# A change to a kernel

A Trainium2 kernel in Tile. Each change is traced through the code before it is run; then its result is given, and at the end why.

## The inputs

From the reference program:

~~~python
D_MODEL = 2048
BATCH = 1
SEQ = 256
DEPTH = 1
GDN_HEADS = 8
GDN_HEAD_DIM = 128
GDN_WIDTH = GDN_HEADS * GDN_HEAD_DIM
GDN_CONV = 4
GDN_CHUNK = 64
MOBA_HEADS = 8
MOBA_HEAD_DIM = 128
MOBA_WIDTH = MOBA_HEADS * MOBA_HEAD_DIM
MOBA_BLOCK = 256
MOBA_TOPK = 3
MOBA_QBLOCK = 64
ROPE_THETA = 500000.0
ROPE_DIM = MOBA_HEAD_DIM // 4
D_FF = 5632
FFN_CONV = 3
NORM_EPS = 1e-6
NEG_INF = -1e30
IN_SPLITS = (3 * GDN_WIDTH, GDN_HEADS, GDN_HEADS, GDN_WIDTH, 3 * MOBA_WIDTH, D_MODEL, D_MODEL)
IN_DIM = sum(IN_SPLITS)
kernel_name = "hybrid_gdn_moba_convffn"
_drawn_inputs = setup_inputs
def setup_inputs(seed: int = 0) -> dict:
    key = jax.random.key(seed)
    ks = jax.random.split(key, 20)
    f32 = jnp.float32
    L = DEPTH
    def nrm(k, shape, scale):
        return jax.random.normal(k, shape, f32) * scale
    x = nrm(ks[0], (BATCH, SEQ, D_MODEL), 1.0)
    positions = jnp.broadcast_to(jnp.arange(SEQ, dtype=jnp.int32), (BATCH, SEQ))
    ln1 = 1.0 + nrm(ks[1], (L, D_MODEL), 0.02)
    w_in = nrm(ks[2], (L, D_MODEL, IN_DIM), D_MODEL ** -0.5)
    gdn_conv = nrm(ks[3], (L, GDN_CONV, 3 * GDN_WIDTH), GDN_CONV ** -0.5)
    gdn_a_log = jnp.log(jax.random.uniform(ks[4], (L, GDN_HEADS), f32, 1.0, 16.0))
    dt = jnp.exp(jax.random.uniform(ks[5], (L, GDN_HEADS), f32, math.log(1e-3), math.log(1e-1)))
    gdn_dt_bias = dt + jnp.log(-jnp.expm1(-dt))
    gdn_norm = 1.0 + nrm(ks[6], (L, GDN_HEAD_DIM), 0.02)
    w_branch_a = nrm(ks[7], (L, GDN_WIDTH, D_MODEL), GDN_WIDTH ** -0.5)
    w_branch_b = nrm(ks[8], (L, MOBA_WIDTH, D_MODEL), MOBA_WIDTH ** -0.5)
    w_out = nrm(ks[9], (L, D_MODEL, D_MODEL), D_MODEL ** -0.5)
    ln2 = 1.0 + nrm(ks[10], (L, D_MODEL), 0.02)
    w_up = nrm(ks[11], (L, D_MODEL, 2 * D_FF), D_MODEL ** -0.5)
    ffn_conv = nrm(ks[12], (L, FFN_CONV, 2 * D_FF), FFN_CONV ** -0.5)
    ffn_conv_bias = nrm(ks[13], (L, 2 * D_FF), 0.01)
    w_down = nrm(ks[14], (L, D_FF, D_MODEL), D_FF ** -0.5)
    final_norm = 1.0 + nrm(ks[15], (D_MODEL,), 0.02)
    return {"x": x, "positions": positions, "ln1": ln1, "w_in": w_in, "gdn_conv": gdn_conv,
            "gdn_a_log": gdn_a_log, "gdn_dt_bias": gdn_dt_bias, "gdn_norm": gdn_norm,
            "w_branch_a": w_branch_a, "w_branch_b": w_branch_b, "w_out": w_out, "ln2": ln2,
            "w_up": w_up, "ffn_conv": ffn_conv, "ffn_conv_bias": ffn_conv_bias,
            "w_down": w_down, "final_norm": final_norm}
def setup_inputs(seed=0):
    import zlib
    import numpy as np
    out = dict(_drawn_inputs(seed))
    spreads = {}
    factors = {'ln1': 4.473, 'gdn_norm': 8.0, 'ln2': 13.867, 'ffn_conv_bias': 27.179, 'final_norm': 7.54}
    for name, (base, spread) in spreads.items():
        noise = np.random.default_rng([zlib.crc32(name.encode()), seed]).standard_normal(out[name].shape)
        drawn = base * np.exp(spread * noise) if base else spread * noise
        out[name] = jnp.asarray(drawn.astype(out[name].dtype))
    for name, factor in factors.items():
        out[name] = (out[name] * factor).astype(out[name].dtype)
    return out
~~~

## The kernel

This version passes the check below. Parts that the changes do not touch are left out, as marked.

~~~python
import math
from contextlib import ExitStack
from fractions import Fraction
import numpy as np
import concourse.bass as bass
import concourse.tile as tile
from concourse import mybir
from concourse._compat import with_exitstack
F32 = mybir.dt.float32
F32R = mybir.dt.float32r
I32 = mybir.dt.int32
AF = mybir.ActivationFunctionType
ALU = mybir.AluOpType
AX = mybir.AxisListType
PSUM = bass.MemoryType.PSUM
P = 128
T = 256
D = 2048
KD = D // P
H = 8
KB = H
DFF = 5632
NF = DFF // P
EPS = 1e-6
EVERY = 1700
PLACE = {"v": 8}
TURN = 48
TURNED = (11,)
KICKS = {"gate": (7,), "up": (1, 23)}
ATT_SCALE = 128 ** -0.5
CONST_FIELDS = [
    ("ident", 128), ("nm", 128), ("mb", 4 * 32), ("nm3", 3 * 128), ("invf", 1), ("rows", 160),
]
def const_array():
    c = {}
    i = np.arange(P)
    c["ident"] = np.eye(P)
    c["nm"] = np.where(i[None, :] >= i[:, None], 0.0, -1e30)
    c["mb"] = np.kron(np.eye(4), np.ones((32, 32)))
    rows = np.zeros((16, 8, 2, 80))
    for r in range(16):
        rows[:, r // 2, :, r % 2 * 32 + r] = 1.0
    c["rows"] = rows
    nm3 = np.zeros((P, 3, P))
    nm3[:, 1:, :] = np.where(i[None, :] <= i[:, None], 0.0, -1e30)[:, None, :]
    c["nm3"] = nm3
    inv = np.float32(500000.0) ** (-np.arange(16, dtype=np.float32) / np.float32(16))
    c["invf"] = np.repeat(inv, 8)
    return np.concatenate([c[n].reshape(P, -1) for n, _ in CONST_FIELDS], axis=1).astype(np.float32)
def pi_parts(scale, n):
    out = []
    two_pi = Fraction("6.283185307179586476925286766559005768394338798750211641949889")
    rest = two_pi * Fraction(scale)
    for i in range(n - 1):
        e = math.floor(math.log2(float(rest))) - 11
        q = Fraction(2) ** e
        part = (rest // q) * q
        out.append(float(part))
        rest -= part
    out.append(float(np.float32(float(rest))))
    return out
@with_exitstack
def layer_kernel(ctx: ExitStack, tc: tile.TileContext, xT, pos, cst, vec, convw, ffw, bdv,
                 w_gdn, w_bd, w_moba, w_mv, w_gate, w_ba, w_bb, w_o, w_up, w_dn, fnorm, out):
    nc = tc.nc
    pe, act, dve, pool, sp = nc.tensor, nc.scalar, nc.vector, nc.gpsimd, nc.sync
    keep = ctx.enter_context(tc.tile_pool(name="keep", bufs=1))
    wst = ExitStack()
    wpool = wst.enter_context(tc.tile_pool(name="wpool", bufs=2))
    def r3(t, b):
        return t.rearrange("p (a b) -> p a b", b=b)
    def mmg(ps, pairs, start=True, stop=True, **kw):
        n = len(pairs)
        for i, (a, b) in enumerate(pairs):
            pe.matmul(ps, a, b, start=(start and i == 0), stop=(stop and i == n - 1), **kw)
    bg = []
    def tick():
        for it in list(bg):
            if next(it, bg) is bg:
                bg.remove(it)
    spent = [0]
    def main_mm(ps, a, b, start, stop):
        pe.matmul(ps, a, b, start=start, stop=stop, skip_group_check=True)
        spent[0] += 215 if b.free_size() > T else 108
        if spent[0] >= EVERY:
            spent[0] = 0
            tick()
    def low(hi, lo, src, eng=None):
        return (eng or dve).tensor_tensor(lo, src, hi.bitcast(F32), op=ALU.subtract)
    def split(hi, lo, src):
        act.copy(hi, src)
        return low(hi, lo, src)
    def three(ah, al, bh, bl):
        return [(ah, bh), (ah, bl), (al, bh)]
    lows = []
    def fetch(src, n=2048):
        raw = wpool.tile([P, 2048], F32, name="wraw", tag="wraw", bufs=4)
        sp.dma_start(raw[:, :n], src)
        return raw
    def load_w(src, n=2048, into=None, piece=1024, raw=None, at=0):
        raw = raw or fetch(src, n)
        wh, wl = into or [wpool.tile([P, 2048 + 64], F32R, name=t, tag=t)[:, at:at + 2048] for t in ("wh", "wl")]
        for o in range(0, n, piece):
            lows.append(split(wh[:, o:o + piece], wl[:, o:o + piece], raw[:, o:o + piece]))
        return wh[:, :n], wl[:, :n]
    vc = keep.tile([P, 33], F32, name="vc")
    sp.dma_start(vc, vec)
    ln1v, ln2v, gnv = vc[:, 0:16], vc[:, 16:32], vc[:, 32:33]
    ffv = keep.tile([P, 88, 4], F32, name="ffv")
    ones = keep.tile([P, P], F32, name="ones")
    pool.memset(ones, 1.0)
    epst = keep.tile([P, 1], F32, name="epst")
    act.activation(epst, ones[:, 0:1], AF.Identity, scale=EPS)
    pst = [None, None, None]
    class Parts:
        def __init__(self, pool, kt, name, turned=0, **kw):
            self.kt = kt
            self.flat = pool.tile([P, kt * 2 * T + turned * (64 + len(TURNED) * T)], F32R, name=name, **kw)
            self.all = self.flat[:, :kt * 2 * T].rearrange("p (k s t) -> p k s t", s=2, t=T)
        def one(self, k, a, turn=False):
            if turn and a and k in TURNED:
                o = self.kt * 2 * T + TURN + TURNED.index(k) * T
                return self.flat[:, o:o + T]
            return self.all[:, k, a, :]
        def two(self, k, a):
            return self.all[:, k:k + 2, a, :]
    def psum_pools(mm, sd):
        if pst[2]:
            pst[2].close()
        pst[2] = ExitStack()
        pst[0] = pst[2].enter_context(tc.tile_pool(name="ps_mm", bufs=mm, space=PSUM, reuse_waits="tile"))
        pst[1] = pst[2].enter_context(tc.tile_pool(name="ps_sd", bufs=sd, space=PSUM, reuse_waits="tile"))
    psum_pools(3, 5)
    def mmt(name):
        return pst[0].tile([P, 2, T], F32, name=name, tag="mm")
    def sdt(name):
        return pst[1].tile([P, 512], F32, name=name, tag="sd")
    def block(ps, j, w, x, kt, k0=0, k1=None, turn=False):
        wh, wl = (r3(t, P) for t in w)
        for k in range(k0, k1 or kt):
            for w_, a in ((wh, 0), (wh, 1), (wl, 0)):
                main_mm(ps[:, j], w_[:, k, :], x.one(k, a, turn), j == k == a == 0 and w_ is wh,
                        k == kt - 1 and w_ is wl)
    def chunk(blocks, x, kt, name, raws=(None, None), piece=1024, steps=((0, 0, None), (1, 0, None)), c=None):
        ps = mmt("ps_" + name)
        ws = {}
        if kt == H:
            w = load_w(blocks, 2 * kt * P, at=24)
            ws = {j: [t[:, j * kt * P:(j + 1) * kt * P] for t in w] for j in range(2)}
        if c in KICKS.get(name, ()):
            ws[0] = load_w(blocks[0], kt * P, raw=raws[0], piece=piece, at=PLACE.get(name, 24))
            idle = sdt("kick")
            for _ in range(3):
                pe.matmul(idle[:, :P], ws[0][0][:, :P], x.one(0, 0)[:, :P], start=True, stop=True)
        for j, k0, k1 in steps:
            if j not in ws:
                ws[j] = load_w(blocks[j], kt * P, raw=raws[j], piece=piece, at=PLACE.get(name, 24))
            block(ps, j, ws[j], x, kt, k0, k1, name in ("gdn", "z", "moba"))
        return ps
    def join(dst, ps, r):
        with tc.high_priority():
            dve.tensor_tensor(dst, ps, r, op=ALU.mult)
    def scaled(xv, lnv, k, x):
        for j in range(xv.shape[1]):
            act.activation(x.one(k + j, 0), xv[:, j, :], AF.Identity, scale=lnv[:, k + j:k + j + 1])
            dve.scalar_tensor_tensor(x.one(k + j, 1), xv[:, j, :], lnv[:, k + j:k + j + 1],
                                     x.one(k + j, 0).bitcast(F32), op0=ALU.mult, op1=ALU.subtract)
    def rstd(parts, tp, name, r=None):
        ps = sdt(name)[:, :T]
        mmg(ps, [(ones, t) for t in parts])
        r = r or tp.tile([P, T], F32, name=name)
        act.activation(r, ps, AF.Sqrt, bias=epst, scale=1.0 / D)
        dve.reciprocal(r, r)
        return r
    def both(r):
        return r[:, None, :].to_broadcast([P, 2, T])
    hst = ExitStack()
    hp = hst.enter_context(tc.tile_pool(name="hp", bufs=1, side="right"))
    hc = Parts(hp, KD, "hc", 1, tag="hc")
    front = ExitStack()
    fk = front.enter_context(tc.tile_pool(name="fk", bufs=1))
    n1 = ExitStack()
    g = n1.enter_context(tc.tile_pool(name="n1", bufs=1, side="right"))
    xs = g.tile([P, KD, T], F32, name="xs")
    warm = sdt("warm")
    for i in range(10):
        pe.matmul(warm[:, :P], ones, ones, start=True, stop=True)
    wq = [wpool.tile([P, 2048], F32, name="wraw", tag="wraw", bufs=4) for _ in range(2)]
    for i in range(4):
        for b in range(2):
            h = slice(4 * i + 2 * b, 4 * i + 2 * b + 2)
            sp.dma_start(wq[b][:, 512 * i:512 * i + 512], w_gdn[b][:, 512 * i:512 * i + 512])
            sp.dma_start(xs[:, h, :], xT[:, h, :])
    ps_q0 = mmt("ps_gdn")
    for i in range(4):
        s = slice(4 * i, 4 * i + 4)
        for b in range(2):
            w = r3(wq[b], P)[:, s]
            dve.tensor_tensor(w, w, ln1v[:, s, None].to_broadcast([P, 4, P]), op=ALU.mult)
        for b in range(2):
            for k in range(4 * i, 4 * i + 4):
                pe.matmul(ps_q0[:, b], r3(wq[b], P)[:, k], xs[:, k], start=(k == b == 0), stop=(k == KD - 1),
                          skip_group_check=True)
    for i in range(4):
        scaled(xs[:, 4 * i:4 * i + 4, :], ln1v, 4 * i, hc)
    for k in TURNED:
        act.copy(hc.one(k, 1, True), hc.one(k, 1).bitcast(F32))
    raws = [fetch(w) for w in (w_gdn[2], w_gdn[3])]
    wbd = g.tile([P, KD, 16], F32, name="wbd")
    sp.dma_start(wbd, w_bd)
    bd = fk.tile([16, 2], F32, name="bd")
    sp.dma_start(bd, bdv)
    cwv = fk.tile([P, 24, 4], F32, name="cwv")
    sp.dma_start(cwv, convw)
    csize = sum(n for _, n in CONST_FIELDS)
    ct = fk.tile([P, csize], F32, name="ct")
    sp.dma_start(ct, cst)
    C, o = {}, 0
    for n, s in CONST_FIELDS:
        C[n] = ct[:, o:o + s]
        o += s
    ident, nm = C["ident"], C["nm"]
    ps_k0 = chunk([w_gdn[2], w_gdn[3]], hc, KD, "gdn", raws)
    sq = []
    for i in range(4):
        sq.append(g.tile([P, 4, T], F32, name=f"sq1_{i}"))
        act.activation(sq[i], xs[:, 4 * i:4 * i + 4, :], AF.Square)
    dve.tensor_tensor(sq[0], sq[0], sq[1], op=ALU.add)
    with tc.issue_after(lows[2].ins):
        dve.tensor_tensor(sq[2], sq[2], sq[3], op=ALU.add)
    dve.tensor_tensor(sq[0], sq[0], sq[2], op=ALU.add)
    dve.tensor_tensor(sq[0][:, 0:2], sq[0][:, 0:2], sq[0][:, 2:4], op=ALU.add)
    dve.tensor_tensor(sq[0][:, 0], sq[0][:, 0], sq[0][:, 1], op=ALU.add)
    wb2 = g.tile([P, KD, 48], F32R, name="wb2")
    pool.memset(wb2.bitcast(F32), 0.0)
    act.copy(wb2[:, :, 0:16], wbd)
    low(wb2[:, :, 0:16], wb2[:, :, 32:48], wbd)
    s = sdt("ps_bd")[:48, :T]
    mmg(s, [(wb2[:, k, :], hc.one(k, a)) for k in range(KD) for a in range(2)])
    R1 = rstd([sq[0][:, 0, :]], fk, "R1")
    R1b = both(R1)
    beta = fk.tile([16, T], F32, name="beta")
    z0 = fk.tile([16, T], F32, name="z0")
    act.copy(z0, s[32:48, :])
    dve.tensor_tensor(z0, z0, s[:16, :], op=ALU.add)
    ea = fk.tile([16, 1], F32, name="ea")
    gc = fk.tile([16, T], F32, name="gc")
    CS = fk.tile([P, 2, P], F32, name="CS")
    cols = fk.tile([P, 7, 16], F32, name="cols")
    n1.close()
    ya = fk.tile([P, H, T], F32, name="ya")
    yb = fk.tile([P, H, T], F32, name="yb")
    m_st = ExitStack()
    m = m_st.enter_context(tc.tile_pool(name="m", bufs=2, reuse_waits="tile"))
    gdn_st = ExitStack()
    dr = gdn_st.enter_context(tc.tile_pool(name="dr", bufs=2, space=bass.MemoryType.DRAM))
    g = gdn_st.enter_context(tc.tile_pool(name="g", bufs=2, side="right", reuse_waits="tile"))
    def rotary():
        posi = m.tile([P, 32], I32, name="posi", tag="pT_")
        sp.dma_start(posi, pos)
        ang = m.tile([P, 32], F32, name="ang", tag="s_")
        dve.tensor_copy(ang, posi)
        dve.tensor_scalar(ang, ang, C["invf"], None, op0=ALU.mult)
        qn = m.tile([P, 32], F32, name="qn", tag="s_")
        MAGIC = 1.5 * 2 ** 23
        def turns(src, scale):
            dve.tensor_scalar(qn, src, 1.0 / (2 * math.pi * scale), MAGIC, op0=ALU.mult, op1=ALU.add)
            dve.tensor_scalar(qn, qn, -MAGIC, None, op0=ALU.add)
        def less(dst, part):
            dve.scalar_tensor_tensor(dst, qn, -part, dst, op0=ALU.mult, op1=ALU.add)
        lo1 = m.tile([P, 32], F32, name="lo1", tag="pT_")
        lo2 = m.tile([P, 32], F32, name="lo2", tag="pT_")
        yield
        b1, b2, b3, b4 = pi_parts(2.0 ** 22, 4)
        turns(ang, 2.0 ** 22)
# ... lines 276 to 278 left out
        dve.tensor_scalar(lo2, qn, -b4, None, op0=ALU.mult)
        yield
        a1, a2, a3 = pi_parts(2.0 ** 11, 3)
        turns(ang, 2.0 ** 11)
# ... lines 283 to 286 left out
        for t in (ang, lo1):
# ... lines 288 to 290 left out
            less(t, f3)
            yield
        dve.tensor_tensor(ang, ang, lo1, op=ALU.add)
        dve.tensor_tensor(ang, ang, lo2, op=ALU.add)
# ... lines 295 to 297 left out
        less(ang, f3)
        dve.tensor_scalar(ang, ang, 3.1415925, -3.1415925, op0=ALU.min, op1=ALU.max)
        cs = m.tile([P, 2, 32], F32, name="cs_", tag="s_")
        act.activation(cs[:, 1], ang, AF.Sin)
        act.activation(cs[:, 0], ang, AF.Sin, scale=0.5)
        dve.tensor_tensor(cs[:, 0], cs[:, 0], cs[:, 0], op=ALU.mult)
        dve.tensor_scalar(cs[:, 0], cs[:, 0], -2.0, 1.0, op0=ALU.mult, op1=ALU.add)
        for a in range(2):
            for j in range(2):
                pool.dma_start(dram(dS, a * 32 * T + j * T, (2 * T, 16), (1, T)), cs[:, a])
        for a in range(2):
            pool.dma_start(CS[:, a], dram(dS, a * 32 * T, (0, 2), (P, 64), (1, P)))
    def decay():
        nz, ez, den, sv, s2, pv, spv, gt = (m.tile([16, T], F32, name=n, tag=t) for n, t in (
            ("nz", "qk0"), ("ez", "qk0"), ("den", "qk1"), ("sv", "qk1"), ("s2", "s_"), ("pv", "s_"),
            ("spv", "pT_"), ("gt", "pT_")))
        dve.tensor_tensor(z0, z0, R1[:16, :], op=ALU.mult)
        act.activation(beta, z0, AF.Sigmoid)
        dve.tensor_scalar(z0, z0, bd[:, 0:1], None, op0=ALU.add)
        dve.scalar_tensor_tensor(nz, z0, -1.0, z0, op0=ALU.mult, op1=ALU.min)
        yield
        act.activation(ez, nz, AF.Exp)
        act.activation(ea, bd[:, 1:2], AF.Exp)
        dve.tensor_scalar(den, ez, 2.0, None, op0=ALU.add)
        dve.reciprocal(den, den)
        dve.tensor_tensor(sv, ez, den, op=ALU.mult)
        dve.tensor_tensor(s2, sv, sv, op=ALU.mult)
        yield
        dve.tensor_scalar(pv, s2, 1.0 / 15, None, op0=ALU.mult)
        for n in (13, 11, 9, 7, 5, 3):
            dve.scalar_tensor_tensor(pv, pv, 1.0 / n, s2, op0=ALU.add, op1=ALU.mult)
        dve.scalar_tensor_tensor(pv, pv, 1.0, sv, op0=ALU.add, op1=ALU.mult)
        yield
        dve.tensor_scalar(spv, z0, 0.0, None, op0=ALU.max)
        dve.scalar_tensor_tensor(spv, pv, 2.0, spv, op0=ALU.mult, op1=ALU.add)
        dve.tensor_scalar(gt, spv, ea, -1.0, op0=ALU.mult, op1=ALU.mult)
        for i in range(2):
            dve.tensor_tensor_scan(gc[:, i * P:(i + 1) * P], ones[:16, :], gt[:, i * P:(i + 1) * P], 0.0,
                                   op0=ALU.mult, op1=ALU.add)
        yield
        pool.dma_start(dG, gc)
        rem = m.tile([16, P], F32, name="rem", tag="qk0")
        dve.tensor_scalar(rem, gc[:, :P], gc[:, P - 1:P], -1.0, op0=ALU.subtract, op1=ALU.mult)
        yield from wait(2)
        pt = sdt("pt_cols")
        for i in range(2):
            pe.transpose(pt[:, i * 16:i * 16 + 16], gc[:, i * P:(i + 1) * P], ident[:16, :16])
            pe.transpose(pt[:, 48 + i * 16:64 + i * 16], beta[:, i * P:(i + 1) * P], ident[:16, :16])
        pe.transpose(pt[:, 32:48], rem, ident[:16, :16])
        for i in range(2):
            pe.transpose(pt[:, 80 + 16 * i:96 + 16 * i], R1[:16, i * P:(i + 1) * P], ident[:16, :16])
        dve.tensor_copy(cols.rearrange("p a b -> p (a b)"), pt[:, :112])
        dve.tensor_scalar(cols[:, 0:2, :].rearrange("p a b -> p (a b)"), pt[:, :32], -1.0, None, op0=ALU.mult)
    def conv4(t, ps, b0, to=None):
        un = g.tile([P, 2, T], F32, name="un", bufs=1)
        join(un, ps, R1b)
        for j in range(2):
            w = cwv[:, b0 + j, :]
            act.activation(t[:, j, :], un[:, j, :], AF.Identity, scale=w[:, 3:4])
            for d in (1, 2, 3):
                dve.scalar_tensor_tensor(t[:, j, d:], un[:, j, :T - d], w[:, 3 - d:4 - d], t[:, j, d:],
                                         op0=ALU.mult, op1=ALU.add)
        if to is None:
            act.activation(t, t, AF.Silu)
        else:
            act.activation(to, t.rearrange("p j (b c) -> p j b c", c=64), AF.Silu)
    dG = dr.tile([16, T], F32, name="dG", bufs=1)
    dS = dr.tile([2, 32, T], F32, name="dS", bufs=1)
    S1 = fk.tile([P, 2, P], F32, name="S1")
    S2 = fk.tile([P, 2, P], F32, name="S2")
    UB = fk.tile([P, 2, 2, P], F32, name="UB")
    for t in (S1, S2, UB):
        pool.memset(t, 0.0)
    def dram(t, offset, *ap):
        return bass.AP(tensor=t.tensor, offset=t.offset + offset, ap=[list(x) for x in ap])
    def wait(n):
        for _ in range(n):
            yield
    def gdn(h0, kq, v):
        gam = g.tile([P, 2, 3, P], F32, name="gam", bufs=1)
        pool.dma_start(gam[:, :, 0:2, :].rearrange("p j a b -> p j (a b)"), dram(dG, (8 + h0) * T, (0, P), (T, 2), (1, T)))
        sq = g.tile([P, 2, T], F32, name="sqq", tag="sq", bufs=1)
        act.activation(sq, kq[:, 1], AF.Square)
        yield from wait(2)
        pq = r3(sdt("ssq")[:, :4], 1)
        for i in range(2):
            for j in range(2):
                pe.matmul(pq[:, 2 * i + j], sq[:, j, i * P:(i + 1) * P], ones[:, :1], start=True, stop=True)
        st = g.tile([P, 8, 4], F32, name="st")
        dve.tensor_scalar(st[:, 0, :], pq[:, :, 0], EPS, P * EPS, op0=ALU.add, op1=ALU.mult)
        dve.tensor_tensor(gam[:, :, 0::2, :], gam[:, :, 0:2, :], nm[:, None, None, :].to_broadcast([P, 2, 2, P]), op=ALU.add)
        for j in range(2):
            c = 8 + h0 + j
            for q, a in enumerate((0, 2, 1)):
                act.activation(gam[:, j, q, :], gam[:, j, q, :], AF.Exp, bias=cols[:, a, c:c + 1])
        yield
        kqh = g.tile([P, 2, 2, T], F32R, name="kqh", bufs=1)
        kql = g.tile([P, 2, 2, T], F32R, name="kql", bufs=1)
        split(kqh, kql, kq)
        yield from wait(2)
        p0 = []
        for j in range(2):
            p0.append(r3(sdt("g0"), T))
            mmg(p0[j], three(kqh[:, 0, j, :P], kql[:, 0, j, :P], kqh[:, :, j, :], kql[:, :, j, :]))
        p1 = sdt("g1").rearrange("p (a b c) -> p a b c", a=2, b=2)
        for j in range(2):
            mmg(p1[:, j], three(kqh[:, 0, j, P:], kql[:, 0, j, P:], kqh[:, :, j, P:], kql[:, :, j, P:]))
        yield
        jk = g.tile([P, P], F32, name="jk", bufs=1)
        for j in range(2):
# ... lines 408 to 410 left out
        rt2 = g.tile([P, 2, 2], F32, name="rt2")
# ... lines 412 to 419 left out
        aq0 = g.tile([P, 2, 2, T], F32, name="aq0")
        aq1 = g.tile([P, 2, 2, P], F32, name="aq1")
        for j in range(2):
            gv = gam[:, j, 0:2, :].rearrange("p a b -> p (a b)")
            dve.scalar_tensor_tensor(aq0[:, j], p0[j], st[:, 3, j:j + 1], gv[:, None, :].to_broadcast([P, 2, T]),
                                     op0=ALU.mult, op1=ALU.mult)
        for j in range(2):
            dve.scalar_tensor_tensor(aq1[:, j], p1[:, j], st[:, 3, 2 + j:3 + j],
                                     gam[:, j, 2:3, :].to_broadcast([P, 2, P]), op0=ALU.mult, op1=ALU.mult)
        pvt = r3(sdt("pvt"), P)
        for i in range(2):
            for b in range(2):
                pe.transpose(pvt[:, 2 * i + b, :], v[:, 2 * i + b, :], ident)
        vb = g.tile([P, 2, 2, P], F32, name="vb")
        dve.tensor_tensor(vb, pvt.rearrange("p (i b) d -> p i b d", b=2), rt2[:, :, :, None].to_broadcast([P, 2, 2, P]),
                          op=ALU.mult)
        dA = dr.tile([4, P + 1, P], F32, name="dA")
        pool.dma_start(dA[0:2, :P].rearrange("j s c -> s j c"), aq0[:, :, 0, :P])
        pool.dma_start(dA[2:4, :P].rearrange("j s c -> s j c"), aq1[:, :, 0, :])
        dC = dr.tile([16, 32, 32], F32, name="dC")
        for e in range(2):
            pool.dma_start(dC[8 * e:8 * e + 8], dram(dA, e * 32 * (P + 1), (64 * (P + 1), 8), (P, 32), (1, 32)))
        Xa = g.tile([P, 33 * 32], F32, name="Xa", bufs=1)
        pool.dma_start(Xa[:, :1024], dram(dC, 0, (1024, 16), (0, 8), (1, 1024)))
        pool.memset(r3(Xa, 33)[:, :, 0:1], -1.0)
        X = g.tile([P, 160], F32, name="X", bufs=1)
        pool.tensor_copy(X, C["rows"])
        yield from wait(10)
        Xd = X.rearrange("p (e x) -> p e x", e=2)[:, :, :64].rearrange(
            "p e (r c) -> p e r c", c=32)
        Ad = Xa.rearrange("p (e x) -> p e x", e=2)[:, :, :512].rearrange("p e (m c) -> p e m c", c=32)
        for i in range(1, 16):
            tm = g.tile([P, 2, 2, 16], F32, name="tm", tag="tm", bufs=1)
            dve.tensor_tensor(tm[:, :, :, :i + 1], Xd[:, :, :, :i + 1],
                              Ad[:, :, None, :i + 1, i].to_broadcast([P, 2, 2, i + 1]), op=ALU.mult)
            dve.tensor_reduce(Xd[:, :, :, i], tm[:, :, :, :i + 1], axis=AX.X, op=ALU.add, negate=True)
            if i % 4 == 3:
                yield
        X0, Xm, X1 = Xd[:, 0, :, :16], r3(X[:, :64], 32)[:, :, 16:], Xd[:, 1, :, :16]
        dX = dr.tile([16, 256], F32, name="dX")
        pool.dma_start(dX.rearrange("q (a r c) -> (q a) r c", r=2, c=16), X1)
        Xr = g.tile([P, 16, 16], F32, name="Xr", tag="xy", bufs=1)
        pool.dma_start(Xr.rearrange("p m c -> p (m c)"), dram(dX, 0, (256, 16), (0, 8), (1, 256)))
        def rows(dst, w, a, neg):
            tm = g.tile([P, 2, 16, 16], F32, name="tw", tag="tm", bufs=1)
            dve.tensor_tensor(tm, w[:, :, None, :].to_broadcast([P, 2, 16, 16]),
                              a.rearrange("p m c -> p c m")[:, None].to_broadcast([P, 2, 16, 16]), op=ALU.mult)
            dve.tensor_reduce(dst, tm, axis=AX.X, op=ALU.add, negate=neg)
        W = g.tile([P, 2, 16], F32, name="W", bufs=1)
        rows(W, X0, r3(Xa[:, :512], 32)[:, :, 16:], True)
        for j in range(2):
            pool.dma_start(S2[64 * j:64 * j + 64, :, 64 * j:64 * j + 64],
                           dram(dA, j * (P + 1) * P + 64, (P, 64), (2 * (P + 1) * P, 2), (1, 64)))
        for q in range(4):
            pool.dma_start(S1[32 * q:32 * q + 32, :, 32 * q:32 * q + 32],
                           dram(dA, q * 64 * (P + 1) + 32, (P, 32), (2 * (P + 1) * P, 2), (1, 32)))
        yield from wait(6)
        rows(Xm, W, Xr, False)
        dE = dr.tile([16, 32, 32], F32, name="dE")
        for e in range(2):
            pool.dma_start(dram(dE, 512 * e, (1024, 16), (64, 8), (1, 64)), X[:, 64 * e:64 * e + 64])
        E = g.tile([P, 2, 2, 32], F32, name="E", bufs=1)
        pool.dma_start(E.rearrange("p e i c -> p (e i) c"), dram(dE, 0, (32, P), (4096, 4), (1, 32)))
        for q in range(4):
            for b in range(2):
                pool.dma_start(UB[32 * q:32 * q + 32, :, b, 32 * q:32 * q + 32],
                               dram(dE, q % 2 * 8192 + q // 2 * 2048 + b * 1024, (32, 32), (4096, 2), (1, 32)))
        yield from wait(7)
        Et = g.tile([P, 2, 32], F32, name="Et", bufs=1)
        dve.transpose(Et, E[:, 0])
        yield
        py = r3(sdt("py")[:, :64], 32)
        for i in range(2):
            pe.matmul(py[:, i], S1[:, i], Et[:, i], start=True, stop=True)
        Y = g.tile([P, 2, 4, 32], F32, name="Y", tag="xy", bufs=1)
# ... lines 495 to 505 left out
        u = g.tile([P, 4, P], F32, name="u", bufs=1)
        def apart(i, b, pw):
            for j in range(2):
                act.copy(u[64 * b:64 * b + 64, 2 * i + j, :], pw[64 * j:64 * j + 64, :])
        for i in range(2):
            p0_ = sdt("w0")[:, :P]
            pe.matmul(p0_, UB[:, i, 0], vb[:, i, 0], start=True, stop=True)
            w0 = g.tile([P, P], F32, name="w0", bufs=1)
# ... lines 514 to 537 left out
        ot = g.tile([P, 4, P], F32, name="ot", bufs=1)
        act.copy(ot, po)
        so = g.tile([P, 4, P], F32, name="so", tag="sq", bufs=1)
# ... lines 541 to 545 left out
        dve.tensor_tensor(ot, ot, st[:, 7, :, None].to_broadcast([P, 4, P]), op=ALU.mult)
        yield from wait(7)
        pot = r3(sdt("pot"), T)
        for i in range(2):
# ... lines 550 to 553 left out
    def pair(w, i):
        return [w[2 * i], w[2 * i + 1]]
    for gr in range(4):
        h0 = 2 * gr
        kq = g.tile([P, 2, 2, T], F32, name="kq", bufs=1)
        v = g.tile([P, 4, 2 * 64], F32, name="v", bufs=1)
        vt = g.tile([P, 2, T], F32, name="vt", bufs=1)
# ... lines 561 to 581 left out
    def moba(h0, q, k, v):
        X_ = m.tile([P, 2, P], F32, name="X_", bufs=1)
        Xc = m.tile([P, 2, P], F32, name="Xc", bufs=1)
        Xs = m.tile([P, 2, P], F32, name="Xs", bufs=1)
        def each(f):
            for a, t in enumerate((q, k)):
                for b in range(2):
                    f(t[16 * b:16 * b + 16].rearrange("p j t -> p (j t)"), b, slice(64 * a, 64 * a + 64))
        each(lambda t, b, o: pool.dma_start(X_[o, b], t))
        yield from wait(3)
        dve.tensor_tensor(Xc, X_, CS[:, 0:1, :].to_broadcast([P, 2, P]), op=ALU.mult)
        for b in range(2):
# ... lines 594 to 596 left out
        each(lambda t, b, o: pool.dma_start(t, Xc[o, b]))
        yield from wait(3)
        py = r3(sdt("py_b"), T)
        ss = []
        for j in range(2):
# ... lines 602 to 604 left out
            s_ = m.tile([P, 3 * P], F32, name="s_")
            ss.append(s_)
            dve.tensor_tensor(s_, ps[:, :3 * P], C["nm3"], op=ALU.add)
            mx = m.tile([P, 4], F32, name="mx")
# ... lines 609 to 616 left out
            yield
        yield from wait(2)
        for j in range(2):
            s_ = ss[j]
# ... lines 621 to 624 left out
            pT = m.tile([P, 3 * P], F32, name="pT_")
# ... lines 626 to 635 left out
    for gr in range(4):
        h0 = 2 * gr
        qk = []
        for a in range(2):
            ps = chunk(pair(w_moba, 2 * gr + a), hc, KD, "moba")
            t = m.tile([P, 2, T], F32, name=f"qk{a}")
            join(t, ps, R1b)
            qk.append(t)
        if gr % 2 == 0:
# ... lines 645 to 654 left out
            v4 = m.tile([P, 2, 2 * T], F32, name="v_")
# ... lines 656 to 659 left out
        if gr == 2:
# ... lines 661 to 664 left out
            gp = y_st.enter_context(tc.tile_pool(name="gp", bufs=1, side="right", reuse_waits="tile"))
    gts = gp.tile([P, 16, 2, T], F32, name="gts")
# ... lines 667 to 672 left out
    yp = y_st.enter_context(tc.tile_pool(name="yp", bufs=1, side="right", reuse_waits="tile"))
# ... lines 674 to 682 left out
    m = m_st.enter_context(tc.tile_pool(name="mp", bufs=1, reuse_waits="tile"))
    m.tile([P, 8], F32, name="before_mc")
    mc = Parts(m, KD, "mc")
    for c in range(8):
        bts = [yp.tile([P, 2, T], F32, name="bt", bufs=3) for _ in range(2)]
        join(bts[0], chunk(w_ba[c], yc[0], H, "br"), gts[:, c])
        ps = chunk(w_bb[c], yc[1], H, "br")
# ... lines 690 to 701 left out
    bkeep = bk.enter_context(tc.tile_pool(name="bkeep", bufs=1, side="right", reuse_waits="tile"))
    bp = ExitStack()
    b = bp.enter_context(tc.tile_pool(name="b", bufs=2, reuse_waits="tile"))
    xst = ExitStack()
    xp = xst.enter_context(tc.tile_pool(name="xp", bufs=1, side="right", reuse_waits="tile"))
    xt = xp.tile([P, 8, KD, 32], F32, name="xt")
    R2 = bkeep.tile([P, T], F32, name="R2")
    sqa = b.tile([P, 2, T], F32, name="sqa", bufs=1)
    h2 = Parts(hp, KD, "h2", 1, tag="hc")
    for c in range(8):
        steps = ((0, 0, KD - 2), (1, 0, 8), (0, KD - 2, KD), (1, 8, KD))
        ps = chunk(pair(w_o, c), mc, KD, "wo", c=c, **({} if c else dict(piece=512, steps=steps)))
        if c % 2 == 0:
            xb = b.tile([P, 4, T], F32, name="xb")
            sp.dma_start(xb, xT[:, 2 * c:2 * c + 4, :])
        xc = xb[:, c % 2 * 2:c % 2 * 2 + 2]
        dve.tensor_tensor(xc, xc, ps, op=ALU.add)
        scaled(xc, ln2v, 2 * c, h2)
        if c == 0:
            act.activation(sqa, xc, AF.Square)
        else:
            sq = b.tile([P, 2, T], F32, name="sq2")
            act.activation(sq, xc, AF.Square)
            (pool if c < 7 else dve).tensor_tensor(sqa, sqa, sq, op=ALU.add)
        if c < 7:
            dve.transpose(xt.rearrange("p a k d -> p k a d")[:, 2 * c:2 * c + 2], xc.rearrange("p k (a t) -> p k a t", t=32))
# ... lines 728 to 733 left out
    b = bk.enter_context(tc.tile_pool(name="b2", bufs=2, reuse_waits="tile"))
    xn = b.tile([P, 2, 4, KD, 32], F32, name="xn", bufs=1)
    for r in range(4):
        for a in range(4):
            pool.dma_start(xn[32 * a:32 * a + 32, :, r].rearrange("p i k d -> p i (k d)"),
                           xt[32 * r:32 * r + 32, a::4].rearrange("p i k d -> p i (k d)"))
    xst.close()
    ak = bk.enter_context(tc.tile_pool(name="ak", bufs=1, side="right", reuse_waits="tile"))
    acts = ak.tile([P, NF, T], F32, name="acts")
    for c in range(NF):
        ps = chunk([w_up[c], w_up[NF + c]], h2, KD, "up", c=c)
        un = b.tile([P, 2, T], F32, name="unf")
        join(un, ps, R2b)
        t = b.tile([P, 2, T], F32, name="cvf")
# ... lines 748 to 753 left out
        sg = b.tile([P, T], F32, name="sg")
        act.activation(sg, t[:, 0, :], AF.Silu)
        pool.tensor_tensor(acts[:, c, :], sg, t[:, 1, :], op=ALU.mult)
    fw = ak.tile([P, D], F32, name="fw")
    act.dma_start(fw, fnorm.to_broadcast([P, D]))
    pst[2].close()
    ps_d = ctx.enter_context(tc.tile_pool(name="ps_d", bufs=1, space=PSUM, reuse_waits="tile"))
    pd = [[ps_d.tile([P, 512], F32, name=f"pd{i}_{n}") for n in range(4)] for i in range(2)]
    order = [(1, 2), (1, 3)] + [(0, n) for n in range(4)] + [(1, 0), (1, 1)]
    def residual(i, n):
        t = pd[i][n].rearrange("p (k r d) -> p k r d", r=4, d=32)
        dve.tensor_tensor(t, t, xn[:, i, :, 4 * n:4 * n + 4].rearrange("p r k d -> p k r d"), op=ALU.add)
    LAST = 4
    wl = {}
    tail = Parts(hp, KD, "tail", 1, tag="hc").flat[:, :8192].rearrange("p (t k n) -> p t k n", t=2, k=2)
    def down(i, n, k, stop=False):
        ah, al, wh, wl_ = wl[k]
        s, c = slice(i * P, (i + 1) * P), slice(n * 512, (n + 1) * 512)
        mmg(pd[i][n], three(ah[:, s], al[:, s], wh[:, c], wl_[:, c]), start=(k == 0), stop=stop,
            skip_group_check=True)
    for k in range(NF):
        last = k >= NF - LAST
        ab = LAST if last else 2
        ah = b.tile([P, T], F32R, name="ah", tag="ah" + "L" * last, bufs=ab)
        al = b.tile([P, T], F32R, name="al", tag="al" + "L" * last, bufs=ab)
        split(ah, al, acts[:, k, :])
        wh, wl_ = load_w(w_dn[k], into=[tail[:, t, k - NF + 2, :] for t in range(2)] if k >= NF - 2 else None)
        wl[k] = (ah, al, wh, wl_)
        if not last:
            for i, n in order:
# ... lines 784 to 787 left out
    for i in range(2):
        sm = b.tile([P, 8], F32, name="sm")
        ots = []
        for n in range(4):
            for k in range(NF - LAST, NF):
                down(i, n, k, stop=(k == NF - 1))
            scr = b.tile([P, 512], F32, name="scr")
            act.activation(scr, pd[i][n], AF.Square, accum_out=sm[:, n:n + 1])
            ots.append(b.tile([P, 512], F32, name="ot_", bufs=5))
            if n < 3:
                dve.tensor_tensor(ots[n], pd[i][n], fw[:, n * 512:(n + 1) * 512], op=ALU.mult)
        dve.tensor_reduce(sm[:, 4:5], sm[:, :4], axis=AX.X, op=ALU.add)
        act.activation(sm[:, 5:6], sm[:, 4:5], AF.Sqrt, bias=epst, scale=1.0 / D)
        dve.reciprocal(sm[:, 6:7], sm[:, 5:6])
        for n in (1, 3, 2, 0):
# ... lines 803 to 805 left out
            elif n == 0:
                dve.tensor_scalar(ots[n], ots[n], sm[:, 6:7], None, op0=ALU.mult)
            else:
                act.mul(ots[n], ots[n], sm[:, 6:7])
            (act if n in (1, 2) else sp).dma_start(out[i * P:(i + 1) * P, c], ots[n])
    bk.close()
    hst.close()
    wst.close()
def blocks(w, cw=P):
    k, n = w.shape
    return w.reshape(k // P, P, n // cw, cw).transpose(2, 1, 0, 3).reshape(n // cw, P, k // P * cw)
def kernel(x, positions, ln1, w_in, gdn_conv, gdn_a_log, gdn_dt_bias, gdn_norm, w_branch_a, w_branch_b,
           w_out, ln2, w_up, ffn_conv, ffn_conv_bias, w_down, final_norm):
    import concourse.bacc as bacc
    from concourse.bass_utils import run_bass_kernel_spmd
    def cols(v):
        return np.asarray(v).reshape(-1, P).T
    def by_group(*ws):
        n = ws[0].shape[0] // 2
        return np.stack([w.reshape(n, 2, P, -1) for w in ws], axis=1).reshape(2 * n * len(ws), P, -1)
    def by_pair(w):
        return w.reshape(-1, 2, P, w.shape[2]).transpose(0, 2, 1, 3).reshape(w.shape[0] // 2, P, -1)
    x, w_in = np.asarray(x), np.asarray(w_in)[0]
    W = H * P
    o = 3 * W + 16
# ... lines 831 to 834 left out
    o += 3 * W
    arrays = {
        "xT": x[0].T.reshape(KD, P, T).transpose(1, 0, 2),
        "pos": np.tile(np.asarray(positions).reshape(8, 32), (16, 1)),
        "cst": const_array(),
        "vec": np.concatenate([cols(np.asarray(ln1)[0]), cols(np.asarray(ln2)[0]), cols(np.asarray(gdn_norm)[0])], axis=1),
        "convw": np.asarray(gdn_conv)[0].reshape(4, 24, P).transpose(2, 1, 0),
        "ffw": np.concatenate([np.asarray(ffn_conv)[0], np.asarray(ffn_conv_bias)], axis=0)
                 .reshape(4, 88, P).transpose(2, 1, 0),
        "bdv": np.stack([np.tile(np.asarray(gdn_dt_bias)[0], 2), np.tile(np.asarray(gdn_a_log)[0], 2)], axis=1),
        "w_gdn": by_group(*(blocks(w_in[:, i * W:(i + 1) * W]) for i in range(3)), z_),
        "w_bd": w_in[:, 3 * W:3 * W + 16].reshape(KD, P, 16).transpose(1, 0, 2),
        "w_moba": by_group(mq, mk),
        "w_mv": mv.reshape(4, 4, P, 2, 512).transpose(3, 0, 2, 1, 4).reshape(8, P, 2048),
        "w_gate": blocks(w_in[:, o:]),
        "w_ba": by_pair(blocks(np.asarray(w_branch_a)[0])),
        "w_bb": by_pair(blocks(np.asarray(w_branch_b)[0])),
        "w_o": blocks(np.asarray(w_out)[0]),
        "w_up": blocks(np.asarray(w_up)[0]),
        "w_dn": np.asarray(w_down)[0].reshape(NF, P, D),
        "fnorm": np.asarray(final_norm).reshape(1, D),
    }
    nc = bacc.Bacc("TRN2", target_bir_lowering=False, num_devices=1)
    ins, args = {}, []
    for name, a in arrays.items():
        a = np.ascontiguousarray(a)
        ins[f"in_{name}"] = a
        args.append(nc.dram_tensor(f"in_{name}", a.shape, mybir.dt.from_np(a.dtype), kind="ExternalInput").ap())
    args.append(nc.dram_tensor("out_0", (T, D), F32, kind="ExternalOutput").ap())
    with tile.TileContext(nc, schedule_with_timeline_sim=True) as tc:
        layer_kernel(tc, *args)
    r = run_bass_kernel_spmd(nc, [ins], core_ids=[0])
    return np.asarray(r.results[0]["out_0"]).reshape(1, T, D)
~~~

## The check

Each version is built for the chip and then run in the instruction-level simulator with its race detector on. The run must end, and the outputs must be finite and agree with the reference within bounds. A version can fail by a data race, a semaphore race, a deadlock, NaN or inf, wrong values, a read of memory that it has not written, or a refusal by the build. The simulator fills memory that was never written with NaN and refuses most reads of bytes that still belong to an earlier tile. Tile gives a tile its slot at its first write; tiles of one tag take their slots in the order in which the code first writes them, while other ready work may be reordered; a deadlock over slots is found when the kernel is built.

## Change 1, to the kernel above

~~~diff
--- before.py
+++ after.py
@@ -88,11 +88,11 @@
     def low(hi, lo, src, eng=None):
         return (eng or dve).tensor_tensor(lo, src, hi.bitcast(F32), op=ALU.subtract)
     def split(hi, lo, src):
-        act.copy(hi, src)
+        highs.append(act.copy(hi, src))
         return low(hi, lo, src)
     def three(ah, al, bh, bl):
         return [(ah, bh), (ah, bl), (al, bh)]
-    lows = []
+    lows, highs = [], []
     def fetch(src, n=2048):
         raw = wpool.tile([P, 2048], F32, name="wraw", tag="wraw", bufs=4)
         sp.dma_start(raw[:, :n], src)
@@ -192,23 +192,31 @@
             sp.dma_start(wq[b][:, 512 * i:512 * i + 512], w_gdn[b][:, 512 * i:512 * i + 512])
             sp.dma_start(xs[:, h, :], xT[:, h, :])
     ps_q0 = mmt("ps_gdn")
+    wq2 = [wpool.tile([P, 2048 + 64], F32R, name=t, tag=t)[:, 24:24 + 2048] for t in ("wh", "wl")]
     for i in range(4):
         s = slice(4 * i, 4 * i + 4)
         for b in range(2):
-            w = r3(wq[b], P)[:, s]
-            dve.tensor_tensor(w, w, ln1v[:, s, None].to_broadcast([P, 4, P]), op=ALU.mult)
+            w = wq[b][:, 512 * i:512 * i + 512]
+            if i < 2:
+                dve.tensor_tensor(r3(w, P), r3(w, P), ln1v[:, s, None].to_broadcast([P, 4, P]), op=ALU.mult)
+            else:
+                o = 1024 * b + 512 * (i - 2)
+                split(wq2[0][:, o:o + 512], wq2[1][:, o:o + 512], w)
+        scaled(xs[:, s, :], ln1v, 4 * i, hc)
         for b in range(2):
             for k in range(4 * i, 4 * i + 4):
-                pe.matmul(ps_q0[:, b], r3(wq[b], P)[:, k], xs[:, k], start=(k == b == 0), stop=(k == KD - 1),
-                          skip_group_check=True)
-    for i in range(4):
-        scaled(xs[:, 4 * i:4 * i + 4, :], ln1v, 4 * i, hc)
-    for k in TURNED:
-        act.copy(hc.one(k, 1, True), hc.one(k, 1).bitcast(F32))
+                if i < 2:
+                    pe.matmul(ps_q0[:, b], r3(wq[b], P)[:, k], xs[:, k], start=(k == b == 0), stop=False,
+                              skip_group_check=True)
+                    continue
+                wh, wl = (r3(t, P)[:, 8 * b + k - 8] for t in wq2)
+                for w_, a in ((wh, 0), (wh, 1), (wl, 0)):
+                    pe.matmul(ps_q0[:, b], w_, hc.one(k, a), start=False, stop=(k == KD - 1 and w_ is wl),
+                              skip_group_check=True)
     raws = [fetch(w) for w in (w_gdn[2], w_gdn[3])]
     wbd = g.tile([P, KD, 16], F32, name="wbd")
     sp.dma_start(wbd, w_bd)
-    bd = fk.tile([16, 2], F32, name="bd")
+    bd = fk.tile([P, 2], F32, name="bd")
     sp.dma_start(bd, bdv)
     cwv = fk.tile([P, 24, 4], F32, name="cwv")
     sp.dma_start(cwv, convw)
@@ -220,12 +228,17 @@
         C[n] = ct[:, o:o + s]
         o += s
     ident, nm = C["ident"], C["nm"]
+    late = len(highs)
     ps_k0 = chunk([w_gdn[2], w_gdn[3]], hc, KD, "gdn", raws)
     sq = []
     for i in range(4):
         sq.append(g.tile([P, 4, T], F32, name=f"sq1_{i}"))
-        act.activation(sq[i], xs[:, 4 * i:4 * i + 4, :], AF.Square)
-    dve.tensor_tensor(sq[0], sq[0], sq[1], op=ALU.add)
+        with tc.issue_after(highs[late].ins):
+            act.activation(sq[i], xs[:, 4 * i:4 * i + 4, :], AF.Square)
+    with tc.issue_after(lows[0].ins):
+        dve.tensor_tensor(sq[0], sq[0], sq[1], op=ALU.add)
+    for k in TURNED:
+        act.copy(hc.one(k, 1, True), hc.one(k, 1).bitcast(F32))
     with tc.issue_after(lows[2].ins):
         dve.tensor_tensor(sq[2], sq[2], sq[3], op=ALU.add)
     dve.tensor_tensor(sq[0], sq[0], sq[2], op=ALU.add)
@@ -243,7 +256,7 @@
     z0 = fk.tile([16, T], F32, name="z0")
     act.copy(z0, s[32:48, :])
     dve.tensor_tensor(z0, z0, s[:16, :], op=ALU.add)
-    ea = fk.tile([16, 1], F32, name="ea")
+    ea = fk.tile([P, 1], F32, name="ea")
     gc = fk.tile([16, T], F32, name="gc")
     CS = fk.tile([P, 2, P], F32, name="CS")
     cols = fk.tile([P, 7, 16], F32, name="cols")
@@ -308,13 +321,15 @@
         for a in range(2):
             pool.dma_start(CS[:, a], dram(dS, a * 32 * T, (0, 2), (P, 64), (1, P)))
     def decay():
-        nz, ez, den, sv, s2, pv, spv, gt = (m.tile([16, T], F32, name=n, tag=t) for n, t in (
-            ("nz", "qk0"), ("ez", "qk0"), ("den", "qk1"), ("sv", "qk1"), ("s2", "s_"), ("pv", "s_"),
-            ("spv", "pT_"), ("gt", "pT_")))
+        d9 = r3(m.tile([P, 9 * 32], F32, name="d9", tag="s_"), 32)
+        zt, nz, ez, den, sv, s2, pv, spv, gt = (d9[:, a] for a in range(9))
+        g16 = m.tile([16, T], F32, name="g16", tag="qk0")
         dve.tensor_tensor(z0, z0, R1[:16, :], op=ALU.mult)
         act.activation(beta, z0, AF.Sigmoid)
-        dve.tensor_scalar(z0, z0, bd[:, 0:1], None, op0=ALU.add)
-        dve.scalar_tensor_tensor(nz, z0, -1.0, z0, op0=ALU.mult, op1=ALU.min)
+        pool.dma_start(zt, z0)
+        yield from wait(2)
+        dve.tensor_scalar(zt, zt, bd[:, 0:1], None, op0=ALU.add)
+        dve.scalar_tensor_tensor(nz, zt, -1.0, zt, op0=ALU.mult, op1=ALU.min)
         yield
         act.activation(ez, nz, AF.Exp)
         act.activation(ea, bd[:, 1:2], AF.Exp)
@@ -328,11 +343,13 @@
             dve.scalar_tensor_tensor(pv, pv, 1.0 / n, s2, op0=ALU.add, op1=ALU.mult)
         dve.scalar_tensor_tensor(pv, pv, 1.0, sv, op0=ALU.add, op1=ALU.mult)
         yield
-        dve.tensor_scalar(spv, z0, 0.0, None, op0=ALU.max)
+        dve.tensor_scalar(spv, zt, 0.0, None, op0=ALU.max)
         dve.scalar_tensor_tensor(spv, pv, 2.0, spv, op0=ALU.mult, op1=ALU.add)
         dve.tensor_scalar(gt, spv, ea, -1.0, op0=ALU.mult, op1=ALU.mult)
+        pool.dma_start(g16, gt)
+        yield from wait(2)
         for i in range(2):
-            dve.tensor_tensor_scan(gc[:, i * P:(i + 1) * P], ones[:16, :], gt[:, i * P:(i + 1) * P], 0.0,
+            dve.tensor_tensor_scan(gc[:, i * P:(i + 1) * P], ones[:16, :], g16[:, i * P:(i + 1) * P], 0.0,
                                    op0=ALU.mult, op1=ALU.add)
         yield
         pool.dma_start(dG, gc)
@@ -841,7 +858,7 @@
         "convw": np.asarray(gdn_conv)[0].reshape(4, 24, P).transpose(2, 1, 0),
         "ffw": np.concatenate([np.asarray(ffn_conv)[0], np.asarray(ffn_conv_bias)], axis=0)
                  .reshape(4, 88, P).transpose(2, 1, 0),
-        "bdv": np.stack([np.tile(np.asarray(gdn_dt_bias)[0], 2), np.tile(np.asarray(gdn_a_log)[0], 2)], axis=1),
+        "bdv": np.repeat(np.stack([np.tile(np.asarray(gdn_dt_bias)[0], 2), np.tile(np.asarray(gdn_a_log)[0], 2)], axis=1), 8, axis=0),
         "w_gdn": by_group(*(blocks(w_in[:, i * W:(i + 1) * W]) for i in range(3)), z_),
         "w_bd": w_in[:, 3 * W:3 * W + 16].reshape(KD, P, 16).transpose(1, 0, 2),
         "w_moba": by_group(mq, mk),
~~~

### Trace

1. The diff, hunk by hunk.
 - `split` records the `act.copy` instruction in a new list `highs`. `lows` is still filled by `load_w`.
 - First weight block: `wq2` takes one `wh` and one `wl` tile. K-tiles 0 to 7 keep the fp32 path and K-tiles 8 to 15 take the split path. `scaled` moves inside the loop. The `TURNED` copy loop is removed here.
 - `bd` grows from [16, 2] to [P, 2].
 - `late = len(highs)` is taken before `chunk(... "gdn", raws)`. The four squares get `issue_after(highs[late].ins)`, the first add gets `issue_after(lows[0].ins)`, and the `TURNED` loop reappears after that add.
 - `ea` grows to [P, 1].
 - `decay` works in `d9` [P, 9, 32], tag `s_`. Two DMAs reshape z0 to zt and gt to `g16`, tag `qk0`.
 - The scan reads `g16`; `bdv` is repeated 8 times on axis 0.

2. `split`. `highs` is a closure name bound beside `lows`, before any call. `load_w` appends the return value of `low`, which is unchanged. Nothing in memory moves.

3. `wq2` slots and indices. The tags `wh` and `wl` have two slots each, and `wq2` takes the first of each. `ps_k0` then loads j = 0 into the second and j = 1 back into the first, after the `ps_q0` matmuls release it. Those matmuls depend only on `wq`, `xs`, `hc` and `wq2`, so no cycle forms here.
 For i = 2, b = 0, o = 0; i = 3, b = 0, o = 512; i = 2, b = 1, o = 1024; i = 3, b = 1, o = 1536. The reader takes `8 * b + k - 8`: k = 8, b = 0 is block 0 at column 0; k = 15, b = 1 is block 15 at column 1920. Writer and reader agree.

4. Is ln1 applied once? For i < 2 the weight is multiplied by ln1 and the moving operand is raw `xs`. For i >= 2 the weight `w` is raw and `hc.one(k, a)` holds ln1·x. Each product carries ln1 once. `scaled` precedes the matmuls of its own i, so `hc` for k = 8 to 15 is written first. These reads call `hc.one(k, a)` without `turn`, so k = 11, a = 1 comes from the plain region.

5. Accumulation flags. `ps_q0` is [P, 2, 256] fp32, 2048 bytes, one bank. The only start is at k = 0, b = 0, and the trip b = 1, k = 0 finds its bits clear and overwrites. The Trainium skill's PSUM page states that `first_mm` clears the whole bank's bits and that a later matmul overwrites where the bit is clear. The remaining matmuls add. Closed.

6. The moved `TURNED` loop. Does anything between the old place and the new place read the turned region? The call in between is `ps_k0 = chunk([w_gdn[2], w_gdn[3]], hc, KD, "gdn", raws)`. In `chunk`, kt is 16, so the `kt == H` branch is skipped; c is None and "gdn" is not in `KICKS`. Steps are (0, 0, None) and (1, 0, None).
 Each calls `block(ps, j, ws[j], x, kt, k0, k1, name in ("gdn", "z", "moba"))`, and the last argument is True for "gdn". In `block`, the middle product (wh, 1) reads `x.one(k, 1, True)`.
 - k = 0, a = 1: 0 is not in `TURNED`, so the plain region, written by `scaled`.
 - k = 11, a = 0: `a` is falsy, plain region.
 - k = 11, a = 1: `turn and a and k in TURNED` holds, so o = 16·512 + 48 + 0 = 8240 and the read covers `flat[:, 8240:8496]`.
 - k = 15, a = 1: plain region.
 So both j = 0 and j = 1 read columns 8240 to 8495 of `hc`.

7. Who has written those columns by then? `hc` is `Parts(hp, KD, "hc", 1, tag="hc")`, with width 8192 + 64 + 256 = 8512. `scaled` writes `x.one(k + j, 0)` and `x.one(k + j, 1)` without `turn`, all within columns 0 to 8191. The only writer of 8240 to 8495 is `act.copy(hc.one(k, 1, True), ...)`, which now follows the chunk in the code. No memset of `hc` is printed, and the tile is the first of its tag in the `hp` pool.

8. Could Tile run the copy ahead of the matmul anyway? Tile traces dependencies in code order, so the matmul is an access before the write. The copy becomes a write after that read and must wait for it, whatever the scheduler prefers. The order read, then write, is therefore fixed on every schedule, and the matmul streams 256 columns that no instruction has filled. The simulator fills such bytes with NaN, which would reach `ps_k0` and every later use of key group 0.

9. The issue-after edges. Four highs come from `wq2` (two i, two b), so `late` is 4 and `highs[4]` is the first piece of `ps_k0`'s first block, on the Activation queue, as are the squares. `lows[0]` is that same block's first `load_w` entry, on the Vector queue, as is the add; `wq2`'s calls bypass `lows`. No edge points backward in code.

10. `decay`. `zt` [128, 32] holds z0's 4096 values, row p being head row p // 8, and `bdv` repeated 8 gives 128 matching rows. `d9` has 9·32 columns and 1152 bytes, under the `s_` tile's 1536. `bd` and `ea` at [P, 1] match. The DMA of gt to `g16` inverts the first reshape. Each `d9` slice is written before it is read: zt by DMA, nz from zt, ez from nz, and onward. `g16` and `rem` share `qk0`, with `g16` read by the scan before `rem` is filled. The `s_` sharing with `rotary`, partly left out, rests on unprinted driver lines.

11. Weighing. The arithmetic of the split path and of `decay` closes. The one fault is the read in step 6, certain on every schedule and met within the first chunk, before any of the decay work. The forecast is a read of never-written memory, surfacing as the simulator's NaN fill if the read itself were let through.

Verdict before the run: it reads memory that it has not written, or goes out of bounds (chance of passing: 3 in 100).

### Result

The version read memory that it had not written, or went out of bounds.

~~~text
RuntimeError: Attempt to read data for sbuf tensor hc_77 (id: 10) accessed memory that's uninitialized
~~~

## Trying a fix

Steps 6 to 8 found this fault. The message's hc_77 is the tile behind `hc`; its unwritten bytes are columns 8240 to 8495, which `ps_k0` reads at k = 11. While `ps_k0` reads the turned region, the `TURNED` copy has to precede `chunk`; its move is the only faulty line.

~~~diff
--- before.py
+++ after.py
@@ -229,4 +229,6 @@
         o += s
     ident, nm = C["ident"], C["nm"]
+    for k in TURNED:
+        act.copy(hc.one(k, 1, True), hc.one(k, 1).bitcast(F32))
     late = len(highs)
     ps_k0 = chunk([w_gdn[2], w_gdn[3]], hc, KD, "gdn", raws)
@@ -238,6 +240,4 @@
     with tc.issue_after(lows[0].ins):
         dve.tensor_tensor(sq[0], sq[0], sq[1], op=ALU.add)
-    for k in TURNED:
-        act.copy(hc.one(k, 1, True), hc.one(k, 1).bitcast(F32))
     with tc.issue_after(lows[2].ins):
         dve.tensor_tensor(sq[2], sq[2], sq[3], op=ALU.add)
~~~

The copy now fills columns 8240 to 8495 after `scaled` wrote k = 11 and before both blocks of `ps_k0` read them. It does not touch `highs`, so `late` stays 4, and no space is added. The remaining risk is hidden behind the first fault: `decay` now has four more yields, and `d9` shares `s_` with `rotary` under driver lines that are left out. If `gdn` started before `dG` is written, another unwritten read would show. Chance of passing: 82 in 100.

The patched version passed the check.

The run confirms that the copy ahead of `ps_k0` cures the fault; it was not run on a chip. The patch cures the fault and gives up the later place of the copy. Directly after the loop that calls `scaled`, its old place, would also do. The cause's "its unwritten bytes are columns 8240 to 8495" is too narrow: 8192 to 8239 and 8496 to 8511 are unwritten too, but unread. The `decay` risk, which rested on left-out driver lines, did not appear.

## Why change 1 failed

A matmul's read of a tile needs a write of the same bytes earlier in the code, because Tile takes dependencies in code order and cannot let a later copy feed an earlier matmul. The rule comes from the trace and the simulator's refusal. Before the change, the copy loop's place ahead of the chunk protected the turned read. A chip would be harmed as well: the matmul would multiply whatever those SBUF bytes held into `ps_k0` (not run).

The trace in hindsight. Steps 6 to 8 decided it, and they hold. Step 8's NaN was only the consequence if the read were let through; the result shows that the read itself was refused. The patched version keeps the `wq2` path, the issue-after edges and the `decay` reshape, so what steps 3 to 5, 9 and 10 argued is borne out in the simulator. Step 10 left the `rotary` sharing open on unprinted lines; the run raised no fault there.

To carry over. When a change moves the write of a buffer region later, list every call in between and evaluate its flags with the real arguments, to see whether any read selects that region.
